# A change to a kernel

A Trainium2 kernel in raw Bass. Each change is traced through the code before it is run; then its result is given, and at the end why.

## The inputs

From the reference program:

~~~python
D_MODEL = 1024
BATCH = 1
SEQ = 2048
DEPTH = 1
CTX_LEN = 256
GRID_W = 64
MIX_W = D_MODEL
HEAD_DIM = 64
ATT_W = MIX_W // 2
HYENA_W = MIX_W - ATT_W
N_HEADS = ATT_W // HEAD_DIM
N_KV_HEADS = 2
GQA_GROUP = N_HEADS // N_KV_HEADS
KV_W = N_KV_HEADS * HEAD_DIM
ATT_SCALE = HEAD_DIM ** -0.5
WINDOW = 128
Q_BLOCK = 128
NEG_INF = -1e30
ROPE_THETA = 10000.0
ROPE_PAIRS = HEAD_DIM // 4
HYENA_ORDER = 2
HYENA_PROJ_W = (HYENA_ORDER + 1) * HYENA_W
HYENA_BANDS = 16
HYENA_EMB = 2 * HYENA_BANDS + 1
HYENA_FILTER_HIDDEN = 64
SHORT_CONV = 3
DECAY_TARGET = 1e-2
FAST_DECAY_PCT = 0.3
SLOW_DECAY_PCT = 1.5
K_OFF = ATT_W
V_OFF = ATT_W + KV_W
HY_OFF = ATT_W + 2 * KV_W
PROJ_W = HY_OFF + HYENA_PROJ_W
N_GROUPS = 4
EXPERTS_PER_GROUP = 8
N_EXPERTS = N_GROUPS * EXPERTS_PER_GROUP
EXPERT_HIDDEN = D_MODEL // 2
TOP_K = 2
MOE_BLOCK = 128
EPS = 1e-6
kernel_name = 'hymba_swa_hyena_hmoe_dit_block'
~~~

The reference program's inputs, by name, type and shape:

~~~text
x: float32 [1, 2048, 1024]
c: float32 [1, 1024]
ctx: float32 [1, 256, 1024]
c_ctx: float32 [1024]
ada_w: float32 [1, 1024, 6144]
ada_b: float32 [1, 6144]
norm1_w: float32 [1, 1024]
w_in: float32 [1, 1024, 2304]
q_norm_w: float32 [1, 64]
k_norm_w: float32 [1, 64]
attn_sink: float32 [1, 8]
hy_conv_w: float32 [1, 3, 1536]
hy_conv_b: float32 [1, 1536]
hy_w1: float32 [1, 33, 64]
hy_b1: float32 [1, 64]
hy_w2: float32 [1, 64, 64]
hy_b2: float32 [1, 64]
hy_w3: float32 [1, 64, 2048]
hy_sin_freq: float32 [1, 2, 64]
hy_skip: float32 [1, 2, 512]
group_norm_w: float32 [1, 1024]
w_out: float32 [1, 1024, 1024]
norm2_w: float32 [1, 1024]
router_g_w: float32 [1, 1024, 4]
router_g_b: float32 [1, 4]
router_e_w: float32 [1, 1024, 32]
router_e_b: float32 [1, 32]
exp_w1: float32 [1, 32, 1024, 512]
exp_w3: float32 [1, 32, 1024, 512]
exp_w2: float32 [1, 32, 512, 1024]
~~~

## The kernel

This version passes the check below. Parts that the changes do not touch are left out, as marked.

~~~python
from contextlib import ExitStack, contextmanager
import numpy as np
import concourse.bass as bass
from concourse import mybir
F32 = mybir.dt.float32
F32R = mybir.dt.float32r
I32 = mybir.dt.int32
U32 = mybir.dt.uint32
ALU = mybir.AluOpType
ACT = mybir.ActivationFunctionType
AX = mybir.AxisListType
P = 128
D = 1024
T = 2048
C = 256
KT = D // P
NT = T // P
HD = 64
NH, NKV = 8, 2
AW = 512
HW = 512
Q = 16
NE = 32
NG, EPG = 4, 8
FH = 512
EPS = 1e-6
SCALE = HD ** -0.5
NEG = -1e30
LANE = 128
NL = HW // LANE
NOWHERE = 4095
CAP = T
C_ADAB, C_N1, C_N2, C_GN, C_CW, C_CB, C_QN, C_KN, C_B1, C_B2, C_SF = 0, 48, 56, 64, 72, 108, 120, 121, 122, 123, 124
def constants():
# ... lines 35 to 117 left out
    k["pair_swap"] = (c[:, None] == (c[None, :] ^ 16)) * 1.0
    k["ident"] = np.eye(P)
# ... lines 120 to 130 stand in the diff
    out["token"] = (np.arange(P)[:, None] + P * np.arange(NT)[None]).astype(np.int32)
    return out
class Env:
    def __init__(self, nc, stack, inputs, debug=False):
        self.nc, self.stack, self.i, self.debug = nc, stack, inputs, debug
        self.sems = {}
    def sem(self, name):
        assert name not in self.sems
        self.sems[name] = self.nc.alloc_semaphore(name=name)
        return self.sems[name]
# ... lines 141 to 149 left out
    def sb(self, stack, name, shape, dt=F32):
        return stack.enter_context(self.nc.sbuf_tensor("sb_" + name, shape, dt))
    def ps(self, stack, name, shape, dt=F32):
        return stack.enter_context(self.nc.psum_tensor("ps_" + name, shape, dt))
# ... lines 154 to 158 left out
        self.eng, self.sem, self.n = eng, sem, 0
# ... lines 160 to 163 left out
    def wait(self, n=None):
        self.eng.wait_ge(self.sem, self.n if n is None else n)
def stage12(e, g):
    nc = e.nc
    steps = [(o, q) for q in range(Q) for o in range(2)]
    N = len(steps)
    NX = NT + 2
    CW = 384
    CHUNKS = T // 512
# ... lines 173 to 202 left out
        half = e.sb(st, "half", [P, 1])
# ... lines 204 to 206 left out
        tp = e.ps(st, "tp", [P, KT, P])
# ... lines 208 to 214 left out
        zeroed = e.sem("s1_zeroed")
# ... lines 216 to 268 left out
        tables = [
            (w3[0:64, :, :], w3_src[0]), (w3[64:, :, :], w3_src[1]),
            (fwd[:, :, :, :], i["dft_fwd"].rearrange("p (q r k) -> p q r k", q=Q, r=2)),
        ]
# ... lines 273 to 578 left out
def stage3(e, g):
    nc, i = e.nc, e.i
    PW = 256
    order = [2, 0, 1] + list(range(3, 9))
    CH = T // 512
    qk = [("k", 4, n) for n in range(CH)] + [("kc", 4, 0)] + [("q", ct, n) for ct in range(4) for n in range(CH)]
    hy = [(ct, n) for ct in range(12) for n in range(CH)]
    with e.stage() as st:
# ... lines 587 to 600 left out
        ld = e.sem("s3_tables_loaded")
# ... lines 602 to 619 left out
        dve = e.sem("s3_dve")
        zeroed = e.sem("s3_zeroed")
# ... lines 622 to 628 stand in the diff
            for n, pc in enumerate(order):
                if n >= 3:
                    sp.wait_ge(wdone, n - 2)
                src = i["w_in"][0, :, pc * PW:(pc + 1) * PW].rearrange("(k p) c -> p k c", p=P)
                sp.dma_start(w[:, n % 3, :, :], src).then_inc(ldw[n % 3], 16)
# ... lines 634 to 640 stand in the diff
                pc = order.index(ct // 2)
                pe.wait_ge(ldw[pc % 3], 16 * (pc // 3 + 1))
                if n >= 4:
                    pe.wait_ge(w_qw, n - 3)
                N = C if kind == "kc" else 512
# ... lines 646 to 653 left out
            def norm(n, kind):
                N = C if kind == "kc" else 512
# ... lines 656 to 659 left out
                pe.matmul(ap[:, b, 0:N], ones[:, :], sq[:, n % 2, 0:N], start=True, stop=True)
                pe.matmul(ap[:, b + 1, 0:N], swap[:, :], qw[:, n % 2, 0:N], start=True, stop=True).then_inc(aux, 1)
# ... lines 662 to 668 stand in the diff
                    for t in range(NV):
# ... lines 670 to 767 left out
        def _(ve):
# ... lines 769 to 778 left out
            for n, (kind, ct, c) in enumerate(qk):
                N = C if kind == "kc" else 512
# ... lines 781 to 799 left out
            for ct in range(12):
# ... lines 801 to 807 left out
                ch.wait()
                ch(ve.scalar_tensor_tensor(out=y[:, b, :], in0=u[:, b, 0:T], scalar=wc[0], in1=y[:, b, :],
                                           op0=ALU.mult, op1=ALU.add))
                ch.wait()
                ve.scalar_tensor_tensor(out=y[:, b, :], in0=u[:, b, 2:T + 2], scalar=wc[2], in1=y[:, b, :],
# ... lines 813 to 820 stand in the diff
                for h in range(2):
                    src = rot[HD * h:HD * h + HD, n % 2, 0:N]
                    if kind == "q":
# ... lines 824 to 830 stand in the diff
            pool.wait_ge(zeroed, 5)
def stage4(e, g):
    nc, i = e.nc, e.i
    jobs = [(2 * r + l, o) for r in range(NL // 2) for o in range(2) for l in range(2)]
    NJ = len(jobs)
# ... lines 836 to 851 left out
    with e.stage() as st:
# ... lines 853 to 858 left out
        sp_ = e.sb(st, "sp", [P, 4, 32, 32])
# ... lines 860 to 865 left out
        ld = e.sem("s4_forward_table_loaded")
# ... lines 867 to 1090 left out
            def copy(s, j, n, dst):
                u = use_of[s, j, n]
                if uses[u] != "a":
                    return
                act.wait_ge(r_mm, u + 1)
                act.copy(dst, by_step(rg[:, u % NB, :]) if s == "T2" else rg[:, u % NB, :]).then_inc(r_act, 1)
# ... lines 1097 to 1138 left out
        def _(ve):
            ch = Chain(ve, dve)
            def copy(s, j, n, dst):
                u = use_of[s, j, n]
                if uses[u] != "v":
                    return
                ve.wait_ge(r_mm, u + 1)
                ve.tensor_copy(dst, by_step(rg[:, u % NB, :]) if s == "T2" else rg[:, u % NB, :]).then_inc(r_dve, 1)
# ... lines 1147 to 1168 left out
            for j in range(NJ + 1):
                back, front = j >= 1, j + 1 < NJ
# ... lines 1171 to 1186 left out
        def _(pool):
# ... lines 1188 to 1195 left out
class Tile:
    def __init__(self, half, off):
        self.half, self.par = half + off // 2, off % 2
        self.n = 2 * half + off
    def back(self, k):
        return Tile(self.half, self.par - k)
def wait(eng, sem, value):
# ... lines 1203 to 1219 stand in the diff
    with e.stage() as st:
        with nc.sbuf_tensor("sb_raw_wo", [P, KT, D], F32) as wo:
            pass
        wol = e.sb(st, "wol", [P, KT, D], F32R)
        woh = e.sb(st, "woh", [P, KT, D], F32R)
# ... lines 1225 to 1231 stand in the diff
        ones = e.sb(st, "ones", [P, 1])
# ... lines 1233 to 1249 stand in the diff
        mixl = e.sb(st, "mixl", [P, KT, P], F32R)
        xr = [e.sb(st, f"xres{b}", [P, D]) for b in range(2)]
        x2 = [e.sb(st, f"x2_{b}", [P, D]) for b in range(2)]
        xn = [e.sb(st, f"xn2_{b}", [P, D]) for b in range(2)]
        h2T = e.sb(st, "h2T", [P, KT, P])
        lg = e.sb(st, "lg", [P, 2, NG + NE])
        gexp = e.sb(st, "gexp", [P, 2, NG])
        r4 = e.sb(st, "r4", [P, 2, 16])
        oh = e.sb(st, "oh", [P, 4, 8])
        powers = e.sb(st, "powers", [P, 3])
        selg = e.sb(st, "selg", [P, NG, EPG])
        pick = e.sb(st, "pick", [P, 2, 3, NE])
        pos = e.sb(st, "pos", [P, 2, NE])
# ... lines 1263 to 1276 stand in the diff
        filled = e.sem("s5_table_filled")
        ld_q = [e.sem(f"s5_queries_loaded{b}") for b in range(2)]
        ld_x = [e.sem(f"s5_rows_loaded{b}") for b in range(2)]
        qk = e.sem("s5_scores")
        sm = e.sem("s5_scores_masked")
        nmx = e.sem("s5_maximum")
        ex = e.sem("s5_exponentials")
        esn = e.sem("s5_sink_argument")
# ... lines 1285 to 1291 stand in the diff
        t1 = e.sem("s5_mixer_turned")
        t1v = e.sem("s5_mixer_turned_copied_v")
# ... lines 1294 to 1302 left out
        lgd = e.sem("s5_logits_copied")
        rt1 = e.sem("s5_experts_picked")
        gex = e.sem("s5_gate_exponentials")
# ... lines 1306 to 1311 left out
        ps = e.sem("s5_pool")
        ld_h = [e.sem(f"s5_hyena_rows_loaded{b}") for b in range(2)]
        n2d = e.sem("s5_residual_variance_inverted")
# ... lines 1315 to 1321 stand in the diff
                  (rb[:, 0:NG], i["router_g_b"][0].partition_broadcast(P)),
# ... lines 1323 to 1330 stand in the diff
                sp.dma_start(dst, src).then_inc(ld, 16)
            def step(t, scores, values, project, route, place):
# ... lines 1333 to 1342 stand in the diff
                if values:
                    wait(sp, res, t.n - 1)
                    sp.dma_start(xr[t.par][:, :], i["x"][0, bass.ds(t.n * P, P), :]).then_inc(ld_x[t.par], 16)
                if route:
                    b = t.back(2)
                    sp.wait_ge(res, b.n + 1)
                    sp.dma_start(e.out[0, bass.ds(b.n * P, P), :], x2[b.par][:, :]).then_inc(st_x[b.par], 16)
                    sp.wait_ge(xnd, b.n + 1)
                    sp.dma_start(g.xn_dram[bass.ds(b.n * P, P), :], xn[b.par][:, :]).then_inc(st_x[b.par], 16)
            pipeline(sp, step)
            for b in range(2):
                sp.wait_ge(st_x[b], 32 * (NT // 2))
        @block.gpsimd
        def _(pool):
            carry = g.carry
            pool.memset(fill, NOWHERE).then_inc(setup, 1)
# ... lines 1359 to 1393 stand in the diff
                    pool.wait_ge(sq2, b.n + 1)
                    pool.sem_inc(passed_p, 1)
                    do(pool.tensor_scalar(n2[:, 2:3], n2[:, 3:4], 1.0 / D, EPS, ALU.mult, ALU.add))
                    rsqrt(n2[:, 0:1], n2[:, 2:3], 1).then_inc(n2d, 1)
# ... lines 1398 to 1403 stand in the diff
                    pool.sem_inc(passed_p, 1)
                    do(pool.tensor_tensor(pxs[:, 0, :], pxs[:, 0, :], carry[:, :], ALU.add))
# ... lines 1406 to 1421 left out
                    pool.wait_ge(rec_ok, pl.n + 1)
                    pool.sem_inc(passed_p, 1)
                    for k in range(2):
                        pool.indirect_dma_start(g.table[0:NE * CAP, :],
# ... lines 1426 to 1509 stand in the diff
                if project:
                    pe.wait_ge(mxn, pj.n + 1)
                    for k in range(KT):
# ... lines 1513 to 1554 stand in the diff
                    wait(act, sqa, min(ro.n + 2, NT) if isinstance(ro.n, int) else ro.n + 2)
                    wait(act, xnd, ro.n)
                    act.activation(xn[ro.par][:, :], x2[ro.par][:, :], ACT.Square, accum_out=n2[:, 3:4]).then_inc(sq2, 1)
# ... lines 1558 to 1564 stand in the diff
                head(3)
                head(4)
                if route:
                    act.wait_ge(t2, ro.n + 1)
                    wait(act, rt, ro.n)
                    for k in range(4, KT):
                        ins = act.activation(h2T[:, k, :], M[:, 1, (k % 4) * P:(k % 4 + 1) * P], ACT.Identity,
                                             bias=g.mods[:, 0, 24 + k:25 + k], scale=g.scale2[:, k:k + 1])
                    ins.then_inc(t2a, 1)
                head(5)
                head(6)
                if project:
                    act.wait_ge(t1, pj.n + 1)
# ... lines 1578 to 1583 stand in the diff
                if values:
                    act.wait_ge(att, t.n + 1)
                    act.wait_ge(ld_h[t.par], 16 * (t.half + 1))
# ... lines 1587 to 1589 left out
                    act.activation(mixn[:, 1, :], mix[t.par][:, 1, :], ACT.Square, accum_out=ms[:, t.par, 1:2]).then_inc(sqa, 1)
            pipeline(act, step)
        @block.vector
# ... lines 1593 to 1633 stand in the diff
                head(4)
                if route:
                    ve.wait_ge(t2, ro.n + 1)
                    wait(ve, rt, ro.n)
# ... lines 1638 to 1641 left out
                if place:
                    ve.wait_ge(px, pl.n + 1)
                    wait(ve, rec_ok, pl.n)
                    ve.tensor_copy(pxs[:, :, :], R[:, 64:192].rearrange("p (a b) -> p a b", a=2)[:, :, 0:NE]).then_inc(pxr, 1)
                head(5)
                head(6)
                if route:
                    ve.wait_ge(rt, ro.n + 1)
                    wait(ve, rec_ok, ro.n - 1)
                    ve.tensor_tensor(lg[:, ro.par, :], R[:, 0:NG + NE], rb[:, :], ALU.add).then_inc(lgd, 1)
                head(7)
                if project:
                    ve.wait_ge(t1a, pj.n + 1)
                    wait(ve, op, 2 * pj.n)
                    ve.tensor_tensor(mixl[:, :, :].rearrange("p k t -> p (k t)"), M[:, :, :].rearrange("p a b -> p (a b)"),
                                     mixh[:, :, :].rearrange("p k t -> p (k t)").bitcast(F32), ALU.subtract).then_inc(t1v, 1)
# ... lines 1658 to 1689 stand in the diff
    FT = FH // P
    PARTS = 4
    LOT = 32
# ... lines 1693 to 1698 left out
    with e.stage() as st:
# ... lines 1700 to 1720 left out
        lg = e.sb(st, "lot_gated", [P, 2, 2 * LOT])
# ... lines 1722 to 1727 left out
        ld = e.sem("s6_gate_row_loaded")
# ... lines 1729 to 1752 left out
        lgd = e.sem("s6_lot_gated")
# ... lines 1754 to 1761 left out
        passed = e.sem("s6_waits_passed")
# ... lines 1763 to 1803 left out
            def do(ins):
                ins.then_inc(cnt0, 1)
                ve.wait_ge(cnt0, 1)
                ve.sem_clear(cnt0)
# ... lines 1808 to 2094 left out
def program(nc, inputs, out, debug=False):
    with ExitStack() as stack:
# ... lines 2097 to 2099 left out
        g.cols = e.sb(stack, "cols", [P, P])
# ... lines 2101 to 2103 left out
        g.ident = e.sb(stack, "ident", [P, P])
        g.filt_dram = e.dram("filt", [2, NL, Q, 2, P, LANE])
        g.gate_dram = e.dram("gate", [2 * D])
        g.hy_dram = e.dram("hy_in", [3, T, HW])
        mid = stack.enter_context(ExitStack())
        g.hT = mid.enter_context(nc.sbuf_tensor("sb_hT", [P, KT, T], F32, side="right"))
        g.hcT = mid.enter_context(nc.sbuf_tensor("sb_hcT", [P, KT, C], F32, side="right"))
        stage12(e, g)
# ... lines 2112 to 2118 stand in the diff
        g.hyo_dram = e.dram("hy_out", [T, HW])
        stage4(e, g)
        g.xn_dram = e.dram("xn", [T, D])
# ... lines 2122 to 2142 left out
~~~

## The check

Each version is built for the chip and then run in the instruction-level simulator with its race detector on. The run must end, and the outputs must be finite and agree with the reference within bounds. A version can fail by a data race, a semaphore race, a deadlock, NaN or inf, wrong values, a read of memory that it has not written, or a refusal by the build. The simulator fills memory that was never written with NaN and refuses most reads of bytes that still belong to an earlier tile.

## Change 1, to the kernel above

~~~diff
--- before.py
+++ after.py
@@ -120,11 +120,10 @@
     k["upper"] = (c[:, None] < c[None, :]) * 1.0
     qi, kj = np.arange(P)[:, None], np.arange(3 * P)[None, :] - P
     band = np.where(np.abs(kj - qi) <= P, 0.0, NEG)
-    k["mask"] = np.concatenate([np.zeros((P, C)), band], axis=1)
-    kb = np.zeros((1, NKV, C + T + 2 * P))
-    kb[:, :, C:C + P] = NEG
-    kb[:, :, C + P + T:] = NEG
-    k["key_bias"] = kb.reshape(1, -1)
+    masks = np.stack([np.concatenate([np.zeros((P, C)), band], axis=1)] * 3, axis=1)
+    masks[:, 0, C:C + P] = NEG
+    masks[:, 2, C + 2 * P:] = NEG
+    k["mask"] = masks.reshape(P, -1)
     k["rank8"] = np.broadcast_to(8.0 - np.arange(8)[None], (P, 8))
     k["slot0"] = np.broadcast_to(float(CAP) * np.arange(NE)[None], (P, NE))
     out = {n: np.ascontiguousarray(v, dtype=np.float32) for n, v in k.items()}
@@ -622,7 +621,7 @@
         mod_v = e.sem("s3_modulated_v")
         mod_a = e.sem("s3_modulated_a")
         NV, NQ = NT + 2, len(qk)
-        kpos = {"k": lambda n: C + P + 512 * n, "kc": lambda n: 0}
+        keys = {"k": lambda c: (slice(0, HD), P + 512 * c), "kc": lambda c: (slice(HD, 2 * HD), 0)}
         block = st.enter_context(nc.Block())
         @block.sync
         def _(sp):
@@ -634,7 +633,6 @@
                 if n == 0:
                     for dst, src in ((ones, "head_ones"), (swap, "pair_swap"), (cos, "rope_cos"), (sin, "rope_sin")):
                         sp.dma_start(dst[:, :], i[src]).then_inc(ld, 16)
-                    sp.dma_start(g.kT[HD:HD + 1, :, :].rearrange("p a t -> p (a t)"), i["key_bias"]).then_inc(ld, 16)
         @block.tensor
         def _(pe):
             def product(n, kind, ct, c):
@@ -662,7 +660,7 @@
             for n, (kind, ct, c) in enumerate(qk):
                 product(n, kind, ct, c)
                 if n == 1:
-                    pe.wait_ge(ld, 16 * 5)
+                    pe.wait_ge(ld, 16 * 4)
                 if n >= 1:
                     norm(n - 1, qk[n - 1][0])
                 if n == 4:
@@ -813,8 +811,8 @@
                                         op0=ALU.mult, op1=ALU.add).then_inc(conv, 1)
         @block.gpsimd
         def _(pool):
-            pool.memset(g.kT[0:HD, :, C:C + P], 0.0).then_inc(zeroed, 1)
-            pool.memset(g.kT[0:HD, :, C + P + T:], 0.0).then_inc(zeroed, 1)
+            pool.memset(g.kT[0:HD, :, 0:P], 0.0).then_inc(zeroed, 1)
+            pool.memset(g.kT[0:HD, :, P + T:], 0.0).then_inc(zeroed, 1)
             for n, (kind, ct, c) in enumerate(qk):
                 N = C if kind == "kc" else 512
                 pool.wait_ge(rotd, n + 1)
@@ -824,7 +822,8 @@
                         dst = g.q_dram[4 * c:4 * c + 4, :, 2 * ct + h, :].rearrange("b d t -> d b t")
                         src = src.rearrange("p (b t) -> p b t", t=P)
                     else:
-                        dst = g.kT[0:HD, h, kpos[kind](c):kpos[kind](c) + N]
+                        part, at = keys[kind](c)
+                        dst = g.kT[part, h, at:at + N]
                     pool.dma_start(dst, src).then_inc(st_q[n % 2], 16)
             for b in range(2):
                 pool.wait_ge(st_q[b], 32 * ((len(qk) - b + 1) // 2))
@@ -1203,17 +1202,8 @@
     if not (isinstance(value, int) and value <= 0):
         eng.wait_ge(sem, value)
 def pipeline(eng, step):
-    step(Tile(0, -1), True, False, False, False, False)
-    step(Tile(0, 0), True, True, False, False, False)
-    step(Tile(0, 1), True, True, True, False, False)
-    step(Tile(0, 2), True, True, True, True, False)
-    with eng.Fori(1, NT // 2 - 1) as j:
-        for off in (1, 2):
-            step(Tile(j, off), True, True, True, True, True)
-    step(Tile(0, NT - 1), False, True, True, True, True)
-    step(Tile(0, NT), False, False, True, True, True)
-    step(Tile(0, NT + 1), False, False, False, True, True)
-    step(Tile(0, NT + 2), False, False, False, False, True)
+    for n in range(-1, NT + 3):
+        step(Tile(0, n), n + 1 < NT, 0 <= n < NT, 0 <= n - 1 < NT, 0 <= n - 2 < NT, 0 <= n - 3)
 def stage5(e, g):
     nc, i = e.nc, e.i
     KEYS = C + 3 * P
@@ -1225,7 +1215,7 @@
         rw = e.sb(st, "rw", [P, KT, NG + NE])
         rb = e.sb(st, "rb", [P, NG + NE])
         g1 = e.sb(st, "g1row", [P, D])
-        mask = e.sb(st, "mask", [P, KEYS])
+        mask = e.sb(st, "mask", [P, 3, KEYS])
         nsink = e.sb(st, "nsink", [P, NH])
         sink = e.sb(st, "sink", [P, NH])
         upper = e.sb(st, "upper", [P, P])
@@ -1233,17 +1223,18 @@
         rank8 = e.sb(st, "rank8", [P, 8])
         slot0 = e.sb(st, "slot0", [P, NE])
         token = e.sb(st, "token", [P, NT], I32)
-        qb = [e.sb(st, f"qb{b}", [HD + 1, NH, P]) for b in range(2)]
-        pr = [e.sb(st, f"pr{b}", [P, NH, KEYS]) for b in range(2)]
-        fill = pr[1][:, :, :].rearrange("p a b -> p (a b)")[:, 0:(NE * CAP + P) * 2 // P].bitcast(I32)
+        qb = [e.sb(st, f"qb{b}", [2 * HD, NH, P]) for b in range(2)]
+        pr = e.sb(st, "pr", [P, NH, KEYS])
+        pt = e.sb(st, "pt", [P, NH * 5, P])
+        ot = e.sb(st, "ot", [P, NH // 2, P])
+        fill = pt[:, :, :].rearrange("p a b -> p (a b)")[:, 0:(NE * CAP + P) * 2 // P].bitcast(I32)
         mx = e.sb(st, "mx", [P, 2, NH])
         nm = e.sb(st, "nm", [P, 2, NH])
         rsum = e.sb(st, "rsum", [P, 2, NH])
         esk = e.sb(st, "esk", [P, 2, NH])
-        pt = e.sb(st, "pt", [P, 2, KEYS])
         mix = [e.sb(st, f"mix{b}", [P, 2, HW]) for b in range(2)]
         ms = e.sb(st, "ms", [P, 2, 2])
-        nw = e.sb(st, "nw", [P, 3, 2])
+        nw = e.sb(st, "nw", [P, 2, 2])
         n2 = e.sb(st, "n2", [P, 4])
         mixn = e.sb(st, "mixn", [P, 2, HW])
         mixh = e.sb(st, "mixh", [P, KT, P], F32R)
@@ -1263,14 +1254,14 @@
         pxs = e.sb(st, "pxs", [P, 2, NE])
         idx = e.sb(st, "idx", [P, 2, 2], I32)
         rec = e.sb(st, "rec", [P, 2, 2, 2], I32)
-        S = e.ps(st, "S", [P, 2, 512])
+        S = e.ps(st, "S", [P, 2 * 512])
         PT = e.ps(st, "PT", [P, 2, 512])
-        O = e.ps(st, "O", [P, NH, HD])
+        OT = e.ps(st, "OT", [P, 2, 2, P])
         M = e.ps(st, "M", [P, 2, 512])
         R = e.ps(st, "R", [P, 512])
         ld = e.sem("s5_tables_loaded")
         ld_later = e.sem("s5_later_tables_loaded")
-        wo_w = e.sem("s5_w_out_weighted")
+        ld_wo = e.sem("s5_w_out_loaded")
         wo_hi = e.sem("s5_w_out_high")
         wo_lo = e.sem("s5_w_out_low")
         setup = e.sem("s5_set_up")
@@ -1285,7 +1276,11 @@
         eso = e.sem("s5_sink_exponential")
         tp = e.sem("s5_exponentials_turned")
         tc = e.sem("s5_turned_copied")
-        pv = e.sem("s5_head_values")
+        pv = e.sem("s5_values_product")
+        otc = e.sem("s5_values_copied")
+        ott = e.sem("s5_values_turned")
+        mxr = e.sem("s5_mixer_rstd")
+        picked = e.sem("s5_picks_ready")
         att = e.sem("s5_attention_scaled")
         sqa = e.sem("s5_mixer_squares")
         mxn = e.sem("s5_mixer_normalised")
@@ -1315,7 +1310,7 @@
         passed = e.sem("s5_waits_passed_v")
         passed_p = e.sem("s5_waits_passed_p")
         block = st.enter_context(nc.Block())
-        tables = [(mask[:, :], i["mask"]), (sink[:, :], i["attn_sink"][0].partition_broadcast(P))]
+        tables = [(mask[:, :, :], i["mask"].rearrange("p (a k) -> p a k", a=3)), (sink[:, :], i["attn_sink"][0].partition_broadcast(P))]
         later = [
                   (upper[:, :], i["upper"]), (rank8[:, :], i["rank8"]), (slot0[:, :], i["slot0"]),
                   (token[:, :], i["token"]),
@@ -1323,8 +1318,9 @@
                   (rb[:, NG:], i["router_e_b"][0].partition_broadcast(P)),
                   (rw[:, :, 0:NG], i["router_g_w"][0].rearrange("(k p) n -> p k n", p=P)),
                   (rw[:, :, NG:], i["router_e_w"][0].rearrange("(k p) n -> p k n", p=P)),
-                  (g1[:, :], g.gate_dram[0:D].partition_broadcast(P)),
-                  (wo[:, :, :], i["w_out"][0].rearrange("(k p) n -> p k n", p=P))]
+                  (g1[:, :], g.gate_dram[0:D].partition_broadcast(P))]
+        order = [4 * (p % 2) + p // 2 for p in range(NH)]
+        turns = [(0, 1), (2,), (3,), (4,), (5, 6), (7,), (8,), (9,)]
         @block.sync
         def _(sp):
             for dst, src in tables:
@@ -1333,10 +1329,12 @@
                 if scores:
                     b = t.back(-1)
                     wait(sp, qk, 8 * (b.n - 1))
-                    sp.dma_start(qb[b.par][0:HD, :, :], g.q_dram[bass.ds(b.n, 1)].rearrange("a d h t -> (a d) h t"))\
-                      .then_inc(ld_q[b.par], 16)
+                    for part in (slice(0, HD), slice(HD, 2 * HD)):
+                        sp.dma_start(qb[b.par][part, :, :], g.q_dram[bass.ds(b.n, 1)].rearrange("a d h t -> (a d) h t"))\
+                          .then_inc(ld_q[b.par], 16)
                     wait(sp, mxn, b.n - 1)
                     if isinstance(b.n, int) and b.n == 0:
+                        sp.dma_start(wo[:, :, :], i["w_out"][0].rearrange("(k p) n -> p k n", p=P)).then_inc(ld_wo, 16)
                         for dst, src in later:
                             sp.dma_start(dst, src).then_inc(ld_later, 16)
                     sp.dma_start(mix[b.par][:, 1, :], g.hyo_dram[bass.ds(b.n * P, P), :]).then_inc(ld_h[b.par], 16)
@@ -1359,35 +1357,15 @@
             pool.memset(carry[:, :], 0.0).then_inc(setup, 1)
             pool.memset(powers[:, 0:1], -1.0).then_inc(setup, 1)
             pool.memset(powers[:, 1:3], -0.5).then_inc(setup, 1)
-            pool.wait_ge(setup, 8)
+            pool.wait_ge(setup, 6)
             pool.dma_start(g.table.rearrange("(p a) c -> p (a c)", p=P), fill).then_inc(filled, 16)
             pool.wait_ge(filled, 16)
-            pool.wait_ge(ld_later, 16 * len(later))
-            for k in range(KT):
-                pool.tensor_scalar(wo[:, k, :], wo[:, k, :], g.cols[:, C_GN + k:C_GN + k + 1], None, ALU.mult)\
-                    .then_inc(wo_w, 1)
-            pool.wait_ge(wo_w, KT)
-            for k in range(0, KT, 2):
-                part = slice(k, k + 2)
-                pool.tensor_copy(woh[:, part, :], wo[:, part, :]).then_inc(wo_hi, 1)
-                pool.wait_ge(wo_hi, k // 2 + 1)
-                pool.tensor_tensor(wol[:, part, :], wo[:, part, :], woh[:, part, :].bitcast(F32), ALU.subtract).then_inc(wo_lo, 1)
             def do(ins):
                 ins.then_inc(ps, 1)
                 pool.wait_ge(ps, 1)
                 pool.sem_clear(ps)
             def rsqrt(y, v, n):
                 return pool.tensor_tensor(y, v, powers[:, 1:1 + n], ALU.pow)
-            def largest(out, x, n):
-                do(pool.tensor_scalar(out, x[:, 0:1], x[:, 1:2], x[:, 2:3], ALU.max, ALU.max))
-                for k in range(3, n - 1, 2):
-                    do(pool.tensor_scalar(out, out, x[:, k:k + 1], x[:, k + 1:k + 2], ALU.max, ALU.max))
-                do(pool.tensor_scalar(out, out, x[:, n - 1:n], None, ALU.max))
-            def one_hot(out, x, m, n, col):
-                do(pool.tensor_scalar(out, x, m, None, ALU.is_equal))
-                do(pool.tensor_tensor(out, out, rank8[:, 0:n], ALU.mult))
-                largest(col, out, n)
-                do(pool.tensor_scalar(out, out, col, None, ALU.is_equal))
             def step(t, scores, values, project, route, place):
                 if route:
                     b = t.back(2)
@@ -1398,6 +1376,14 @@
                 if place:
                     pl = t.back(3)
                     b = pl.par
+                    pool.wait_ge(rt1, pl.n + 1)
+                    pool.sem_inc(passed_p, 1)
+                    do(pool.tensor_tensor(r4[:, b, 3:4], r4[:, b, 2:3], r4[:, b, 1:2], ALU.subtract))
+                    for k in range(2):
+                        do(pool.tensor_tensor(pick[:, b, k, :].rearrange("p (a c) -> p a c", a=NG),
+                                              oh[:, 0, 0:NG].unsqueeze(2).broadcast_to([P, NG, EPG]),
+                                              oh[:, 1 + k, :].unsqueeze(1).broadcast_to([P, NG, EPG]), ALU.mult))
+                    pool.tensor_tensor(pick[:, b, 2, :], pick[:, b, 0, :], pick[:, b, 1, :], ALU.add).then_inc(picked, 1)
                     pool.wait_ge(pxr, pl.n + 1)
                     wait(pool, sc[b], 32 * pl.half)
                     pool.wait_ge(gex, pl.n + 1)
@@ -1426,84 +1412,84 @@
                                                 bass.IndirectOffsetOnAxis(ap=idx[:, b, k:k + 1], axis=0),
                                                 rec[:, b, k, :], None, bounds_check=NE * CAP - 1,
                                                 oob_is_err=True).then_inc(sc[b], 16)
-                if route:
-                    rb_ = t.back(2)
-                    b = rb_.par
-                    pool.wait_ge(lgd, rb_.n + 1)
+                if values:
+                    pool.wait_ge(sqa, t.n + 1)
                     pool.sem_inc(passed_p, 1)
-                    c = r4[:, b, :]
-                    largest(c[:, 1:2], lg[:, b, 0:NG], NG)
-                    do(pool.tensor_scalar(c[:, 0:1], c[:, 1:2], -1.0, None, ALU.mult))
-                    one_hot(oh[:, 0, 0:NG], lg[:, b, 0:NG], c[:, 1:2], NG, c[:, 9:10])
-                    do(pool.tensor_tensor(selg[:, :, :], lg[:, b, NG:].rearrange("p (a c) -> p a c", a=NG),
-                                          oh[:, 0, 0:NG].unsqueeze(2).broadcast_to([P, NG, EPG]), ALU.mult))
-                    do(pool.tensor_tensor(selg[:, 0:2, :], selg[:, 0:2, :], selg[:, 2:4, :], ALU.add))
-                    do(pool.tensor_tensor(oh[:, 3, :], selg[:, 0, :], selg[:, 1, :], ALU.add))
-                    largest(c[:, 1:2], oh[:, 3, :], EPG)
-                    one_hot(oh[:, 1, :], oh[:, 3, :], c[:, 1:2], EPG, c[:, 9:10])
-                    do(pool.tensor_scalar(oh[:, 2, :], oh[:, 1, :], -3e38, None, ALU.mult))
-                    do(pool.tensor_tensor(oh[:, 3, :], oh[:, 2, :], oh[:, 3, :], ALU.add))
-                    largest(c[:, 2:3], oh[:, 3, :], EPG)
-                    one_hot(oh[:, 2, :], oh[:, 3, :], c[:, 2:3], EPG, c[:, 9:10])
-                    do(pool.tensor_tensor(c[:, 3:4], c[:, 2:3], c[:, 1:2], ALU.subtract))
-                    for k in range(2):
-                        do(pool.tensor_tensor(pick[:, b, k, :].rearrange("p (a c) -> p a c", a=NG),
-                                              oh[:, 0, 0:NG].unsqueeze(2).broadcast_to([P, NG, EPG]),
-                                              oh[:, 1 + k, :].unsqueeze(1).broadcast_to([P, NG, EPG]), ALU.mult))
-                    pool.tensor_tensor(pick[:, b, 2, :], pick[:, b, 0, :], pick[:, b, 1, :], ALU.add).then_inc(rt1, 1)
+                    do(pool.tensor_scalar(nw[:, 1, :], ms[:, t.par, :], 1.0 / HW, EPS, ALU.mult, ALU.add))
+                    rsqrt(nw[:, 0, :], nw[:, 1, :], 2).then_inc(mxr, 1)
             pipeline(pool, step)
             for b in range(2):
                 pool.wait_ge(sc[b], 32 * (NT // 2))
         @block.tensor
         def _(pe):
-            pe.wait_ge(setup, 8)
+            pe.wait_ge(setup, 6)
             def step(t, scores, values, project, route, place):
                 nx, pj, ro, pl = t.back(-1), t.back(1), t.back(2), t.back(3)
-                def head(h):
+                def head(p):
+                    if values:
+                        for c in turns[p]:
+                            pe.wait_ge(ex, 8 * t.n + (4 * c + 3) // 5 + 1)
+                            if c == 1:
+                                wait(pe, att, t.n)
+                            else:
+                                wait(pe, tc, 10 * t.n + (c - 1 if c else 0))
+                            for a in range(4):
+                                at = 4 * c + a
+                                ins = pe.transpose(PT[:, (t.par + c) % 2, a * P:(a + 1) * P],
+                                                   pr[:, at // 5, (at % 5) * P:(at % 5 + 1) * P], g.ident[:, :])
+                            ins.then_inc(tp, 1)
                     if scores:
-                        if h == 0:
-                            pe.wait_ge(ld_q[nx.par], 16 * (nx.half + 1))
-                        wait(pe, sm, 8 * nx.n + h)
-                        q = qb[nx.par][:, h, :]
+                        if p == 0:
+                            pe.wait_ge(ld_q[nx.par], 32 * (nx.half + 1))
+                        wait(pe, sm, 8 * nx.n + p)
+                        h = order[p]
                         kv = h // 4
-                        pe.matmul(S[:, 0, 0:C], q, g.kT[:, kv, 0:C], start=True, stop=True)
-                        pe.matmul(S[:, 0, C:512], q, g.kT[:, kv, bass.ds(nx.n * P + C, 2 * P)], start=True, stop=True)
-                        pe.matmul(S[:, 1, 0:P], q, g.kT[:, kv, bass.ds(nx.n * P + C + 2 * P, P)],
-                                  start=True, stop=True).then_inc(qk, 1)
-                    if values:
-                        pe.wait_ge(ex, 8 * t.n + h + 1)
-                        wait(pe, tc, 8 * t.n + h)
-                        for a in range(5):
-                            ins = pe.transpose(PT[:, a // 4, (a % 4) * P:(a % 4 + 1) * P],
-                                               pr[t.par][:, h, a * P:(a + 1) * P], g.ident[:, :])
-                        ins.then_inc(tp, 1)
-                        if h > 0:
-                            head_values(h - 1)
-                def head_values(h):
-                    kv = h // 4
-                    pe.wait_ge(tc, 8 * t.n + h + 1)
-                    if h == 0:
-                        wait(pe, att, t.n)
+                        pe.matmul(S[:, 512 - C:512], qb[nx.par][HD:2 * HD, h, :], g.kT[HD:2 * HD, kv, 0:C],
+                                  start=True, stop=True)
+                        pe.matmul(S[:, 512:512 + 3 * P], qb[nx.par][0:HD, h, :],
+                                  g.kT[0:HD, kv, bass.ds(nx.n * P, 3 * P)], start=True, stop=True).then_inc(qk, 1)
+                def tile_values(half):
+                    pe.wait_ge(tc, 10 * t.n + 5 * half + 5)
+                    if half == 0:
+                        wait(pe, otc, t.n)
                     for a in range(5):
-                        v = g.v[:, a, kv * HD:(kv + 1) * HD] if a < 2 else \
-                            g.v[:, bass.ds(t.n + a, 1), kv * HD:(kv + 1) * HD].rearrange("p a d -> p (a d)")
-                        ins = pe.matmul(O[:, h, :], pt[:, h % 2, a * P:(a + 1) * P], v,
-                                        start=(a == 0), stop=(a == 4), skip_group_check=True)
+                        for kv in range(2):
+                            v = g.v[:, a, kv * HD:(kv + 1) * HD] if a < 2 else \
+                                g.v[:, t.n + a, kv * HD:(kv + 1) * HD]
+                            x = pt[:, :, :].rearrange("p (h k a) t -> p k a h t", h=4, k=2)[:, kv, a, 2 * half:2 * half + 2, :]
+                            ins = pe.matmul(OT[kv * HD:(kv + 1) * HD, half, :, :], v, x, start=(a == 0), stop=(a == 4),
+                                            skip_group_check=True)
                     ins.then_inc(pv, 1)
-                for h in range(5):
-                    head(h)
+                def turn_values():
+                    pe.wait_ge(otc, t.n + 1)
+                    pe.wait_ge(tc, 10 * t.n + 9)
+                    for a in range(4):
+                        ins = pe.transpose(PT[:, t.par, a * P:(a + 1) * P], ot[:, a, :], g.ident[:, :])
+                    ins.then_inc(ott, 1)
+                def project_half(half):
+                    cs = slice(half * 512, (half + 1) * 512)
+                    for k in range(KT):
+                        pe.matmul(M[:, half, :], mixh[:, k, :], woh[:, k, cs], start=(k == 0), stop=False)
+                        pe.matmul(M[:, half, :], mixh[:, k, :], wol[:, k, cs], start=False, stop=False)
+                        ins = pe.matmul(M[:, half, :], mixl[:, k, :], woh[:, k, cs], start=False, stop=(k == KT - 1))
+                    ins.then_inc(op, 1)
+                for p in range(4):
+                    head(p)
                 if route:
                     pe.wait_ge(xnd, ro.n + 1)
                     for k in range(KT):
                         ins = pe.transpose(M[:, k // 4, (k % 4) * P:(k % 4 + 1) * P],
                                            xn[ro.par][:, k * P:(k + 1) * P], g.ident[:, :])
                     ins.then_inc(t2, 1)
+                if values:
+                    tile_values(0)
+                head(4)
                 if place:
-                    pe.wait_ge(rt1, pl.n + 1)
+                    pe.wait_ge(picked, pl.n + 1)
                     pe.matmul(R[:, 64:64 + NE], upper[:, :], pick[:, pl.par, 2, :], start=True, stop=True)
                     pe.matmul(R[:, 128:128 + NE], ones[:, :].broadcast_to([P, P]), pick[:, pl.par, 2, :], start=True, stop=True).then_inc(px, 1)
-                for h in range(5, 7):
-                    head(h)
+                for p in range(5, 7):
+                    head(p)
                 if route:
                     pe.wait_ge(t2v, ro.n + 1)
                     pe.wait_ge(t2a, ro.n + 1)
@@ -1513,42 +1499,47 @@
                         ins = pe.transpose(M[:, k // 4, (k % 4) * P:(k % 4 + 1) * P],
                                            mixn[:, k // 4, (k % 4) * P:(k % 4 + 1) * P], g.ident[:, :])
                     ins.then_inc(t1, 1)
+                head(7)
                 if route:
                     if place:
                         pe.wait_ge(pxr, pl.n + 1)
                     for k in range(KT):
                         ins = pe.matmul(R[:, 0:NG + NE], h2T[:, k, :], rw[:, k, :], start=(k == 0), stop=(k == KT - 1))
                     ins.then_inc(rt, 1)
-                head(7)
                 if values:
-                    head_values(7)
+                    tile_values(1)
                 if project and isinstance(t.n, int) and t.n == 1:
                     pe.wait_ge(ld_later, 16 * len(later))
-                    pe.wait_ge(wo_lo, KT // 2)
+                    pe.wait_ge(wo_lo, KT)
                 if project:
                     pe.wait_ge(t1v, pj.n + 1)
-                    for half in range(2):
-                        cs = slice(half * 512, (half + 1) * 512)
-                        for k in range(KT):
-                            pe.matmul(M[:, half, :], mixh[:, k, :], woh[:, k, cs], start=(k == 0), stop=False)
-                            pe.matmul(M[:, half, :], mixh[:, k, :], wol[:, k, cs], start=False, stop=False)
-                            ins = pe.matmul(M[:, half, :], mixl[:, k, :], woh[:, k, cs], start=False, stop=(k == KT - 1))
-                        ins.then_inc(op, 1)
+                    project_half(0)
+                if values:
+                    turn_values()
+                if project:
+                    project_half(1)
             pipeline(pe, step)
         @block.scalar
         def _(act):
             def step(t, scores, values, project, route, place):
                 nx, pj, ro, pl = t.back(-1), t.back(1), t.back(2), t.back(3)
-                def head(h):
+                def head(p):
                     if values:
-                        act.wait_ge(tp, 8 * t.n + h + 1)
-                        wait(act, pv, 8 * t.n + h - 1)
-                        act.copy(pt[:, h % 2, 0:512], PT[:, 0, :])
-                        act.copy(pt[:, h % 2, 512:KEYS], PT[:, 1, 0:P]).then_inc(tc, 1)
+                        if p == 0 and isinstance(t.n, int) and t.n == 0:
+                            act.wait_ge(filled, 16)
+                        for c in turns[p]:
+                            act.wait_ge(tp, 10 * t.n + c + 1)
+                            act.copy(pt[:, 4 * c:4 * c + 4, :].rearrange("p a t -> p (a t)"), PT[:, (t.par + c) % 2, :])\
+                               .then_inc(tc, 1)
                     if scores:
-                        act.wait_ge(nmx, 8 * nx.n + h + 1)
-                        act.activation(pr[nx.par][:, h, :], pr[nx.par][:, h, :], ACT.Exp, bias=nm[:, nx.par, h:h + 1],
-                                       scale=SCALE, accum_out=rsum[:, nx.par, h:h + 1]).then_inc(ex, 1)
+                        act.wait_ge(nmx, 8 * nx.n + p + 1)
+                        act.activation(pr[:, p, :], pr[:, p, :], ACT.Exp, bias=nm[:, nx.par, p:p + 1],
+                                       scale=SCALE, accum_out=rsum[:, nx.par, p:p + 1]).then_inc(ex, 1)
+                    if values and isinstance(t.n, int) and t.n == 0:
+                        if p == 0:
+                            act.wait_ge(ld_wo, 16)
+                        act.activation(woh[:, p, :], wo[:, p, :], ACT.Identity, scale=g.cols[:, C_GN + p:C_GN + p + 1])\
+                           .then_inc(wo_hi, 1)
                 head(0)
                 if route:
                     act.wait_ge(res, ro.n + 1)
@@ -1558,7 +1549,7 @@
                 head(1)
                 head(2)
                 if place:
-                    act.wait_ge(rt1, pl.n + 1)
+                    act.wait_ge(picked, pl.n + 1)
                     act.activation(gexp[:, pl.par, :], lg[:, pl.par, 0:NG], ACT.Exp, bias=r4[:, pl.par, 0:1],
                                    accum_out=r4[:, pl.par, 4:5])
                     act.activation(r4[:, pl.par, 5:6], r4[:, pl.par, 3:4], ACT.Exp).then_inc(gex, 1)
@@ -1578,6 +1569,10 @@
                     wait(act, op, 2 * pj.n)
                     act.copy(mixh[:, :, :].rearrange("p k t -> p (k t)"), M[:, :, :].rearrange("p a b -> p (a b)")).then_inc(t1a, 1)
                 head(7)
+                if values:
+                    act.wait_ge(pv, 2 * t.n + 2)
+                    act.copy(ot[:, :, :].rearrange("p a t -> p (a t)"), OT[:, :, :, :].rearrange("p a b t -> p (a b t)"))\
+                       .then_inc(otc, 1)
                 if scores:
                     act.wait_ge(esn, nx.n + 1)
                     act.activation(esk[:, nx.par, :], esk[:, nx.par, :], ACT.Exp).then_inc(eso, 1)
@@ -1593,41 +1588,77 @@
         def _(ve):
             ve.wait_ge(ld, 16 * len(tables))
             ve.memset(ones[:, :], 1.0).then_inc(setup, 1)
-            for b in range(2):
-                ve.memset(qb[b][HD:HD + 1, :, :], 1.0).then_inc(setup, 1)
             ve.tensor_scalar(nsink[:, :], sink[:, :], -1.0, None, ALU.mult).then_inc(setup, 1)
-            ve.wait_ge(setup, 8)
+            ve.wait_ge(setup, 6)
             def do(ins):
                 ins.then_inc(dve, 1)
                 ve.wait_ge(dve, 1)
                 ve.sem_clear(dve)
             def step(t, scores, values, project, route, place):
                 nx, pj, ro, pl = t.back(-1), t.back(1), t.back(2), t.back(3)
-                def head(h):
+                def head(p):
                     if scores:
-                        ve.wait_ge(qk, 8 * nx.n + h + 1)
-                        wait(ve, tp, 8 * (nx.n - 2) + h + 1)
+                        edge = 1
+                        if isinstance(nx.n, int):
+                            edge = 0 if nx.n == 0 else 2 if nx.n == NT - 1 else 1
+                        ve.wait_ge(qk, 8 * nx.n + p + 1)
                         ve.sem_inc(passed, 1)
-                        ve.tensor_tensor_reduce(out=pr[nx.par][:, h, :], in0=S[:, :, :].rearrange("p a b -> p (a b)")[:, 0:KEYS],
-                                                in1=mask[:, :], scale=1.0, scalar=-3e38, op0=ALU.add, op1=ALU.max,
-                                                accum_out=mx[:, nx.par, h:h + 1]).then_inc(sm, 1)
-                        ve.wait_ge(sm, 8 * nx.n + h + 1)
-                        ve.tensor_scalar(nm[:, nx.par, h:h + 1], mx[:, nx.par, h:h + 1], -SCALE, nsink[:, h:h + 1],
-                                         ALU.mult, ALU.min).then_inc(nmx, 1)
+                        ve.tensor_tensor_reduce(out=pr[:, p, :], in0=S[:, 512 - C:512 + 3 * P],
+                                                in1=mask[:, edge, :], scale=1.0, scalar=-3e38, op0=ALU.add, op1=ALU.max,
+                                                accum_out=mx[:, nx.par, p:p + 1]).then_inc(sm, 1)
+                        ve.wait_ge(sm, 8 * nx.n + p + 1)
+                        ve.tensor_scalar(nm[:, nx.par, p:p + 1], mx[:, nx.par, p:p + 1], -SCALE,
+                                         nsink[:, order[p]:order[p] + 1], ALU.mult, ALU.min).then_inc(nmx, 1)
+                    if values and isinstance(t.n, int) and t.n == 0:
+                        ve.wait_ge(wo_hi, p + 1)
+                        ve.scalar_tensor_tensor(out=wol[:, p, :], in0=wo[:, p, :], scalar=g.cols[:, C_GN + p:C_GN + p + 1],
+                                                in1=woh[:, p, :].bitcast(F32), op0=ALU.mult, op1=ALU.subtract).then_inc(wo_lo, 1)
+                def one_hot(out, x, m, n):
+                    do(ve.scalar_tensor_tensor(out=out, in0=x, scalar=m, in1=rank8[:, 0:n], op0=ALU.is_equal, op1=ALU.mult))
+                    do(ve.tensor_reduce(out=r4[:, pl.par, 9:10], in_=out, axis=AX.X, op=ALU.max))
+                    return ve.tensor_scalar(out, out, r4[:, pl.par, 9:10], None, ALU.is_equal)
+                def pick_group():
+                    x, c = lg[:, pl.par, 0:NG], r4[:, pl.par, :]
+                    ve.wait_ge(lgd, pl.n + 1)
+                    wait(ve, picked, pl.n)
+                    wait(ve, gex, pl.n - 1)
+                    ve.sem_inc(passed, 1)
+                    do(ve.tensor_reduce(out=c[:, 1:2], in_=x, axis=AX.X, op=ALU.max))
+                    do(ve.tensor_scalar(c[:, 0:1], c[:, 1:2], -1.0, None, ALU.mult))
+                    do(one_hot(oh[:, 0, 0:NG], x, c[:, 1:2], NG))
+                def pick_first():
+                    c = r4[:, pl.par, :]
+                    do(ve.tensor_tensor(selg[:, :, :], lg[:, pl.par, NG:].rearrange("p (a c) -> p a c", a=NG),
+                                        oh[:, 0, 0:NG].unsqueeze(2).broadcast_to([P, NG, EPG]), ALU.mult))
+                    do(ve.tensor_tensor(selg[:, 0:2, :], selg[:, 0:2, :], selg[:, 2:4, :], ALU.add))
+                    do(ve.tensor_tensor(oh[:, 3, :], selg[:, 0, :], selg[:, 1, :], ALU.add))
+                    do(ve.tensor_reduce(out=c[:, 1:2], in_=oh[:, 3, :], axis=AX.X, op=ALU.max))
+                    do(one_hot(oh[:, 1, :], oh[:, 3, :], c[:, 1:2], EPG))
+                def pick_second():
+                    c = r4[:, pl.par, :]
+                    do(ve.scalar_tensor_tensor(out=oh[:, 3, :], in0=oh[:, 1, :], scalar=-3e38, in1=oh[:, 3, :],
+                                               op0=ALU.mult, op1=ALU.add))
+                    do(ve.tensor_reduce(out=c[:, 2:3], in_=oh[:, 3, :], axis=AX.X, op=ALU.max))
+                    one_hot(oh[:, 2, :], oh[:, 3, :], c[:, 2:3], EPG).then_inc(rt1, 1)
                 def residual(tile, half):
                     cs = slice(half * 512, (half + 1) * 512)
                     ve.wait_ge(op, 2 * tile.n + half + 1)
                     do(ve.tensor_tensor(x2[tile.par][:, cs], M[:, half, :], g1[:, cs], ALU.mult))
                     return ve.tensor_tensor(x2[tile.par][:, cs], x2[tile.par][:, cs], xr[tile.par][:, cs], ALU.add)
-                if values and isinstance(t.n, int) and t.n == 0:
-                    ve.wait_ge(filled, 16)
                 if values and isinstance(t.n, int) and t.n == 1:
                     ve.wait_ge(ld_later, 16 * len(later))
                 head(0)
                 if route:
                     residual(ro, 1).then_inc(res, 1)
-                for h in range(1, 4):
-                    head(h)
+                if place:
+                    pick_group()
+                head(1)
+                if place:
+                    pick_first()
+                head(2)
+                if place:
+                    pick_second()
+                head(3)
                 if route:
                     ve.wait_ge(n2d, ro.n + 1)
                     ve.tensor_scalar(xn[ro.par][:, :], x2[ro.par][:, :], n2[:, 0:1], None, ALU.mult).then_inc(xnd, 1)
@@ -1658,32 +1689,28 @@
                 if scores:
                     wait(ve, att, nx.n - 1)
                     ve.wait_ge(nmx, 8 * nx.n + 8)
-                    ve.tensor_tensor(esk[:, nx.par, :], sink[:, :], nm[:, nx.par, :], ALU.add).then_inc(esn, 1)
+                    ve.tensor_tensor(esk[:, nx.par, :].rearrange("p (h k) -> p h k", k=2),
+                                     sink[:, :].rearrange("p (k h) -> p h k", k=2),
+                                     nm[:, nx.par, :].rearrange("p (h k) -> p h k", k=2), ALU.add).then_inc(esn, 1)
                 if values:
                     ve.wait_ge(eso, t.n + 1)
-                    ve.wait_ge(pv, 8 * t.n + 8)
                     wait(ve, mxn, t.n - 1)
                     do(ve.tensor_tensor(rsum[:, t.par, :], rsum[:, t.par, :], esk[:, t.par, :], ALU.add))
                     do(ve.reciprocal(rsum[:, t.par, :], rsum[:, t.par, :]))
-                    ve.tensor_tensor(mix[t.par][:, 0, :].rearrange("p (h d) -> p h d", h=NH), O[:, :, :],
-                                     rsum[:, t.par, :].unsqueeze(2).broadcast_to([P, NH, HD]), ALU.mult).then_inc(att, 1)
-                if values:
-                    ve.wait_ge(sqa, t.n + 1)
-                    do(ve.tensor_scalar(nw[:, 2, :], ms[:, t.par, :], 1.0 / HW, EPS, ALU.mult, ALU.add))
-                    y, c, v = nw[:, 0, :], nw[:, 1, :], nw[:, 2, :]
-                    do(ve.tensor_scalar(y.bitcast(I32), v.bitcast(I32), -0.5, float(0x5F3759DF), ALU.mult, ALU.add))
-                    for _ in range(3):
-                        do(ve.tensor_tensor(c, y, y, ALU.mult))
-                        do(ve.tensor_tensor(c, c, v, ALU.mult))
-                        do(ve.tensor_scalar(c, c, -0.5, 1.5, ALU.mult, ALU.add))
-                        do(ve.tensor_tensor(y, y, c, ALU.mult))
-                    wait(ve, t1, t.n)
-                    ve.tensor_scalar(mixn[:, 0, :], mix[t.par][:, 0, :], nw[:, 0, 0:1], None, ALU.mult)
-                    ve.tensor_scalar(mixn[:, 1, :], mix[t.par][:, 1, :], nw[:, 0, 1:2], None, ALU.mult).then_inc(mxn, 1)
+                    ve.wait_ge(ott, t.n + 1)
+                    ve.tensor_tensor(mix[t.par][:, 0, :].rearrange("p (k h d) -> p h k d", k=2, h=4),
+                                     PT[:, t.par, :].rearrange("p (h k d) -> p h k d", h=4, k=2),
+                                     rsum[:, t.par, :].rearrange("p (h k) -> p h k", k=2).unsqueeze(3).broadcast_to([P, 4, 2, HD]),
+                                     ALU.mult).then_inc(att, 1)
                 if project:
                     ve.wait_ge(ld_x[pj.par], 16 * (pj.half + 1))
                     wait(ve, st_x[pj.par], 32 * pj.half)
                     do(residual(pj, 0))
+                if values:
+                    ve.wait_ge(mxr, t.n + 1)
+                    wait(ve, t1, t.n)
+                    ve.tensor_scalar(mixn[:, 0, :], mix[t.par][:, 0, :], nw[:, 0, 0:1], None, ALU.mult)
+                    ve.tensor_scalar(mixn[:, 1, :], mix[t.par][:, 1, :], nw[:, 0, 1:2], None, ALU.mult).then_inc(mxn, 1)
             pipeline(ve, step)
 def stage6(e, g):
     nc, i = e.nc, e.i
@@ -2112,7 +2139,7 @@
         g.q_dram = e.dram("q", [NT + 1, HD, NH, P])
         g.carry = e.sb(stack, "carry", [P, NE])
         att = stack.enter_context(ExitStack())
-        g.kT = e.sb(att, "kT", [HD + 1, NKV, C + T + 2 * P])
+        g.kT = e.sb(att, "kT", [2 * HD, NKV, T + 2 * P])
         g.v = e.sb(att, "v", [P, NT + 4, NKV * HD])
         stage3(e, g)
         mid.close()
~~~

### Trace

1. Hunks in order.
- Constants: `mask` becomes `[P, 3*640]`; `key_bias` goes.
- Stage 3: `keys` replaces `kpos`. Window keys go to `kT[0:64]` at `P+512c`, context keys to `kT[64:128]` at 0. One DMA is dropped and PE waits `16 * 4`; the pad memsets move.
- `pipeline` is unrolled for n = -1..18.
- Stage 5 buffers: `mask`, `qb` with 128 partitions, a single `pr`, a 40-block `pt`, `ot`, and `fill` now over `pt`. PSUM has `S` flat and `OT` in place of `O`.
- Semaphores: `ld_wo`, `otc`, `ott`, `mxr`, `picked` added; `wo_w` gone.
- SP: two query DMAs, and `wo` loaded on `ld_wo`.
- Pool: w_out preparation and top-k leave; pick products move from the route to the place block, and mixer rstd arrives.
- PE: `turns`, row-split scores, `tile_values`, `turn_values`, split projection.
- ACT: chunk copies, `woh`, `ot`. DVE: edge mask, `wol`, picks, tail reordered.
- `program`: `kT` is `[128, 2, 2304]`.

2. Keys and masks. Tile n reads `kT` columns 128n..128n+383, which hold keys 128(n-1) onward because of the P-wide pad. Tile 0 reads the zeroed front pad; tile 15 ends at 2304, the zeroed back pad. Edges 0 and 2 put NEG over those blocks, columns 256..383 and 512..639. Context columns 256 and up of the upper half are unwritten, but only `0:C` is read. The `zeroed` count keeps two kT memsets, so 5 still holds. The PE wait of 64 matches four DMAs. Other waits on stage 3's `ld`, if any, are in left-out lines.

3. Space. Bytes per partition: mask +5120, `pr` -20480, `pt` +15360, `ot` +2048, `kT` -2048, `nw` -8. The net is -8. PSUM: S 2, PT 2, OT 1, M 2, R 1, eight banks. `fill` needs 1026 words of `pt`'s 5120.

4. Startup. `setup` receives four Pool memsets and two DVE operations: 6, as awaited. Is `pt` overwritten while the fill DMA reads it? The first ACT copy at t=0 follows `act.wait_ge(filled, 16)`.

5. Scores. `qb` and `kT` operands both start at partition 64 for context and at 0 for the window. Outputs are `S[256:512]`, bank 0, and `S[512:896]`, bank 1, so the two row tiles never write one bank. DVE reads 256..896, 640 wide. The first matmul carries no increment; the Trainium skill's TensorE page says MATMULs complete in program order, so `qk` on the second covers both. Reuse of S waits `sm >= 8*nx.n + p`. Query loads post 32 per tile, matching `32 * (nx.half + 1)`; Tile(0,-1).back(-1) has half 0, par 0. Reload waits `qk >= 8*(b.n-1)`, all heads of the tile two back.

6. Does the single `pr` lose exponentials? Slot p holds blocks 5p..5p+4. Slot 0 needs chunks 0,1 and `turns[0]` has both; slot 3 ends in chunk 4, `turns[3]`; slot 4 needs 5,6; slot 7 ends in chunk 9. Each is transposed before slot p's `qk`, and DVE overwrites `pr[:, p, :]` only after that `qk`. The reads wait `ex`: chunk 1 (blocks 4..7) waits 8t+2, chunk 9 waits 8t+8. Safe.

7. PT banks, `(t.par + c) % 2`. Chunk c≥2 waits for c-1 copies, so c-2 is out. Chunk 0 takes bank t.par, last used by the previous tile's chunk 9, covered by `tc >= 10t`. Chunk 1 takes the other bank, where the previous tile's turned values sit; it waits `att >= t`. `turn_values` takes bank t.par after chunk 8's copy (10t+9). No ACT or DVE read shares a bank with a PE write.

8. Values. Slot p is head 4(p%2)+p//2. `(h k a)` on `pt` gives kv=k; half 0 needs blocks 0..19, chunks 0..4, and waits 10t+5; half 1 waits 10t+10. Interleaved groups for kv 0 and 1 lie in different quadrants of one bank. Half 1's start clears has_written bits of half 0's finished columns; the PSUM page of the Trainium skill says bits and not data are cleared, so half 0 stands. `otc` guards reuse. After the turn, PT holds (h k d), and mix `(k h d)`, rsum `(h k)` and the sink permutation agree. Overwriting `pt` for tile t+1 needs `tp`, issued after `tile_values(1)` of tile t.

9. w_out. `wo` was released just before `wol`, so the two may share bytes. Is raw `wo[:, p]` destroyed early? ACT makes `woh[:, p]` after `ld_wo`, then DVE, after `wo_hi >= p+1`, computes `wol[:, p]` from the same elements elementwise. Eight slices reach `wo_lo` = KT before PE projects. In the t=0 step DVE issues `nmx` before waiting `wo_hi`, and from DVE ACT needs only `nmx` for that p: no cycle.

10. Removed Pool wait on `ld_later`. Pool reads `slot0` and `token` only in place, after `rt1`; DVE passed `ld_later` at t=1 and issues `rt1` from t=3, so the order carries. PE waits at t=1 itself.

11. Picks. DVE runs them at step t for tile t-3, whose `lgd` came in step t-1. `oh` is single, guarded by `wait(ve, picked, pl.n)`; `r4` column 0 by `gex >= pl.n-1`. The chain DVE `rt1`, Pool `picked`, ACT `gex` and PE `px`, DVE `pxr`, Pool is acyclic: Pool's earlier `sq2` needs only ACT head 0, `res`, and `sqa` and `xnd` of earlier steps. PE's `px` overwrites R after `picked`, which follows the `lgd` read on DVE's queue.

12. Does moving PE `head(7)` before `rt` lock with DVE, which waits `rt` before its own head 7? PE head 7 needs `sm >= 8*nx.n+7`, met by DVE head 6, and `tc >= 10t+8`, met by ACT head 5. PE goes on to `rt`, DVE writes `lgd` and then does head 7. It closes.

13. Tail. ACT: `pv`, `otc`, then `esn`, then `att`. PE: `project_half(0)` after `t1v`, then `turn_values` on `otc`, then half 1. DVE: `t1v`, `esn`, `att` on `ott`, residual on `op >= 2pj+1`, then `mxn` on `mxr`. `mxr` follows `sqa`, which follows `att`, so DVE's read of its own `mix` has a semaphore chain. Pool reuses `nw` after the next `sqa`, later than DVE's previous `mxn` read. M bank 1 is written while DVE reads bank 0 only.

14. End of the pipeline: n=16 projects tile 15, n=17 routes it, n=18 places it; `values` stops at 15, so `v` index peaks at 19 of 20. Counts match the final `32 * (NT // 2)` waits.

15. No fault remains in the printed lines. The riskiest access is the single-buffered `pr` overwrite, closed by the transposes of `turns[p]` preceding that slot's `qk`. Left-out waits and the total semaphore count leave some doubt. The forecast is a pass.

Verdict before the run: it passes the check (chance of passing: 80 in 100).

### Result

The version passed the check.

## Why change 1 passed

A near version failed with a data race:

~~~text
RaceCondition: Single-core race (core 0)
WRITE(sb_r4) without proper synchronization with prior op READ(sb_r4) which is Activation instruction #759, but this WRITE is only synchronized with Activation instructions through #753.
Prior Instruction I-12842 : ACT Activation out=[dt.float32@sb_r4_set+5:[[32, 128], [1, 1]]] in=[dt.float32@sb_r4_set+3:[[32, 128], [1, 1]], 0, 1, 0] func=ActivationFunctionType.Exp  update:S[s5_gate_exponentials]++1
Current Instruction I-8246 :  PL TensorTensor out=[dt.float32@sb_r4_set+3:[[32, 128], [1, 1]]] in=[dt.float32@sb_r4_set+2:[[32, 128], [1, 1]], dt.float32@sb_r4_set+1:[[32, 128], [1, 1]]] op=AluOpType.subtract  update:S[s5_pool]++1
~~~

From that version to this one:

~~~diff
--- before.py
+++ after.py
@@ -1550,5 +1550,5 @@
                 head(2)
                 if place:
-                    act.wait_ge(rt1, pl.n + 1)
+                    act.wait_ge(picked, pl.n + 1)
                     act.activation(gexp[:, pl.par, :], lg[:, pl.par, 0:NG], ACT.Exp, bias=r4[:, pl.par, 0:1],
                                    accum_out=r4[:, pl.par, 4:5])
@@ -1622,4 +1622,5 @@
                     ve.wait_ge(lgd, pl.n + 1)
                     wait(ve, picked, pl.n)
+                    wait(ve, gex, pl.n - 1)
                     ve.sem_inc(passed, 1)
                     do(ve.tensor_reduce(out=c[:, 1:2], in_=x, axis=AX.X, op=ALU.max))
~~~

The version passes. The place most easily broken is the route chain, now split between two engines. In the kernel before change 1, Pool wrote `c[:, 3:4]` and later raised `rt1`, so `act.wait_ge(rt1, pl.n + 1)` covered ACT's read. After the change DVE raises `rt1` once its picks are done, and only then does Pool write `r4[:, b, 3:4]`, the argument of `act.activation(r4[:, pl.par, 5:6], r4[:, pl.par, 3:4], ACT.Exp)`. `rt1` no longer says that column exists; `picked`, raised by Pool's sum of the two pick products, does.

The near version still waited on `rt1`. The message names both parties: the ACT Exp reading `sb_r4_set+3` and the Pool subtract writing it. Likely they belong to one tile, because Pool passes `pool.wait_ge(gex, pl.n + 1)` in every earlier place step, which already orders the Exp two tiles back. The line `act.wait_ge(picked, pl.n + 1)` orders that pair.

The other new line, `wait(ve, gex, pl.n - 1)`, guards DVE's rewrite of column 0, the bias of ACT's other Exp. By Pool's queue order, `wait(ve, picked, pl.n)` already implies that count; whether the checker needs it was not run. The deciding rule, that a wait must follow the last writer of the bytes read, comes from the code and the message.

On a chip. No chip run of this version is shown, and a pass in the simulator leaves that open.

The trace in hindsight. The forecast was right. Step 11 decided it: the chain of `rt1`, `picked` and `gex` is traced there, and it is the chain the near version broke. The step tests it for a cycle and for column 0, but never sets Pool's write of column 3 against ACT's Exp. Step 15 ranks the single `pr` first, which does close, by `turns` and `qk`. Steps 2 and 10 lean partly on left-out lines: the other waits on stage 3's `ld`, and Pool's uses of `slot0` and `token`. The pass settles both for the simulator, with the doubt over the semaphore count.

To carry over. When a sequence of writes is split between two engines, check for each reader that the semaphore it waits on is raised after the last writer of every column it reads, not only after the part that kept the old semaphore name.
